# A change to a kernel

A Trainium2 kernel in raw Bass. Each change is traced through the code before it is run; then its result is given, and at the end why.

## The inputs

From the reference program:

~~~python
D_MODEL = 1024
BATCH = 1
SEQ = 128
DEPTH = 2
DEC_BATCH = 1
DEC_SEQ = 128
PAST_LEN = 128
GRID_W = 64
D_CONV = 512
N_HEADS = 8
HEAD_DIM = 64
V_DIM = 2 * HEAD_DIM
ATTN_W = N_HEADS * V_DIM
AXIS_DIM = HEAD_DIM // 2
ROPE_BASE = 10000.0
Q_BLOCK = 128
D_FF = 2816
N_EXPERTS = 8
TOP_K = 2
D_FF_EXPERT = 1408
N_DENSE = (DEPTH + 1) // 2
N_MOE = DEPTH // 2
ALPHA = (2 * DEPTH) ** 0.25
BETA = (8 * DEPTH) ** -0.25
LN_EPS = 1e-5
D_IN = 3 * D_CONV + 3 * ATTN_W + 2 * D_MODEL
IN_SPLITS = [D_CONV, 2 * D_CONV, 3 * D_CONV, 3 * D_CONV + ATTN_W, 3 * D_CONV + 2 * ATTN_W,
             3 * D_CONV + 3 * ATTN_W, 3 * D_CONV + 3 * ATTN_W + D_MODEL]
kernel_name = 'hybrid_diffusion_conv_diffattn_step'
_drawn_inputs = setup_inputs
def setup_inputs(seed: int = 0) -> dict:
    key = jax.random.key(seed)
    ks = iter(jax.random.split(key, 40))
    def nrm(shape, scale):
        return jax.random.normal(next(ks), shape, jnp.float32) * scale
    d = D_MODEL
    return {
        'x_prompt': nrm((BATCH, SEQ, d), 1.0),
        'x_sample': nrm((DEC_BATCH, DEC_SEQ, d), 1.0),
        'cache_k': nrm((DEC_BATCH, DEPTH, N_HEADS, PAST_LEN, V_DIM), 1.0),
        'cache_v': nrm((DEC_BATCH, DEPTH, N_HEADS, PAST_LEN, V_DIM), 1.0),
        'c': nrm((DEC_BATCH, d), 1.0),
        'c_ctx': nrm((d,), 1.0),
        'ln_in_g': 1.0 + nrm((d,), 0.02),
        'ln_in_b': nrm((d,), 0.02),
        'ada_w': nrm((DEPTH, d, 6 * d), 0.5 * d ** -0.5),
        'ada_b': nrm((DEPTH, 6 * d), 0.02),
        'w_in': nrm((DEPTH, d, D_IN), d ** -0.5),
        'conv_w': nrm((DEPTH, 3, D_CONV), 0.5),
        'conv_b': nrm((DEPTH, D_CONV), 0.02),
        'w_conv_out': nrm((DEPTH, D_CONV, d), D_CONV ** -0.5),
        'lam_q1': nrm((DEPTH, HEAD_DIM), 0.1),
        'lam_k1': nrm((DEPTH, HEAD_DIM), 0.1),
        'lam_q2': nrm((DEPTH, HEAD_DIM), 0.1),
        'lam_k2': nrm((DEPTH, HEAD_DIM), 0.1),
        'subln_g': 1.0 + nrm((DEPTH, V_DIM), 0.02),
        'w_attn_out': nrm((DEPTH, ATTN_W, d), ATTN_W ** -0.5),
        'w_out': nrm((DEPTH, d, d), BETA * d ** -0.5),
        'ln1_g': 1.0 + nrm((DEPTH, d), 0.02),
        'ln1_b': nrm((DEPTH, d), 0.02),
        'ln2_g': 1.0 + nrm((DEPTH, d), 0.02),
        'ln2_b': nrm((DEPTH, d), 0.02),
        'ffn_w_gate': nrm((N_DENSE, d, D_FF), d ** -0.5),
        'ffn_w_up': nrm((N_DENSE, d, D_FF), d ** -0.5),
        'ffn_w_down': nrm((N_DENSE, D_FF, d), BETA * D_FF ** -0.5),
        'moe_router': nrm((N_MOE, d, N_EXPERTS), d ** -0.5),
        'moe_w_gate': nrm((N_MOE, N_EXPERTS, d, D_FF_EXPERT), d ** -0.5),
        'moe_w_up': nrm((N_MOE, N_EXPERTS, d, D_FF_EXPERT), d ** -0.5),
        'moe_w_down': nrm((N_MOE, N_EXPERTS, D_FF_EXPERT, d), BETA * D_FF_EXPERT ** -0.5),
    }
def setup_inputs(seed=0):
    import zlib
    import numpy as np
    out = dict(_drawn_inputs(seed))
    spreads = {}
    factors = {'ln_in_b': 2.677,
     'conv_b': 31.312,
     'lam_q1': 7.013,
     'lam_k1': 8.0,
     'lam_q2': 6.765,
     'lam_k2': 8.0,
     'subln_g': 39.687,
     'ln_in_g': 2.774}
    for name, (base, spread) in spreads.items():
        noise = np.random.default_rng([zlib.crc32(name.encode()), seed]).standard_normal(out[name].shape)
        drawn = base * np.exp(spread * noise) if base else spread * noise
        out[name] = __import__('jax').numpy.asarray(drawn.astype(out[name].dtype))
    for name, factor in factors.items():
        out[name] = (out[name] * factor).astype(out[name].dtype)
    return out
~~~

## The kernel

This version passes the check below. Parts that the changes do not touch are left out, as marked.

~~~python
import math
from contextlib import ExitStack
import concourse.bass as bass
from concourse import mybir
F32 = mybir.dt.float32
F32R = mybir.dt.float32r
ALU = mybir.AluOpType
ACT = mybir.ActivationFunctionType
AX_X = mybir.AxisListType.X
P = 128
D = 1024
KD = D // P
T = 128
G = 2
DEPTH = 2
D_CONV = 512
KC = D_CONV // P
HEADS = 8
HD = 64
VD = 2 * HD
FF = 1408
KF = FF // P
NE = 8
DENSE_PARTS = 2816 // FF
COL = 512
D_IN = 6656
IN_BLOCKS = D_IN // COL
ADA_BLOCKS = 6 * D // COL
# ... lines 29 to 37 stand in the diff
EPS = 1e-5
SCALE = HD ** -0.5
SLOTS = 3
PARTS = 4
UNIT = 1024
# ... lines 43 to 45 left out
JOBS = HEADS * G
IDLE = 8
PASSES = NE + 3
B_GB, B_GC, B_U, B_Q, B_K, B_V, B_GCONV, B_GATTN = 0, 1, 2, 3, 5, 7, 9, 11
# ... lines 50 to 53 left out
def program(nc, a, out):
    with ExitStack() as ctx:
        def sb(name, shape, dt=F32):
            return ctx.enter_context(nc.sbuf_tensor(name, shape, dt))
        def sem(name):
            return ctx.enter_context(nc.semaphore(name))
        raw = sb("raw", [P, SLOTS, PARTS * UNIT])
# ... lines 61 to 68 left out
        cache = sb("cache", [P, 2, HEADS, VD])
        vecT = sb("vecT", [P, P])
        biasT = sb("biasT", [P, P])
        ident = sb("ident", [P, P])
        ada_rows = sb("ada_rows", [P, 2, COL])
        ada_sums = sb("ada_sums", [P, 4, G * QUAD])
        cond = sb("cond", [P, G, KD])
        cond_st = sb("cond_st", [P, KD, 32 + G * (QUAD - 1)])
        adaT = sb("adaT", [P, DEPTH, 6, KD, G])
# ... lines 78 to 101 left out
        one_hot = sb("one_hot", [P, G, NE])
        before = sb("before", [P, P])
        all_ones = sb("all_ones", [P, P])
        over = sb("over", [P, 5, NE])
        wide = sb("wide", [P, 3, 2 * NE])
# ... lines 107 to 113 left out
        qkT = sb("qkT", [P, 2, 3 * T])
        bank = [ctx.enter_context(nc.psum_tensor(f"bank{i}", [P, COL], F32)) for i in range(8)]
        x_rows = nc.dram_tensor("x_rows", [(PASSES + 1) * P, D], F32, kind="Internal").ap()
        gate_rows = nc.dram_tensor("gate_rows", [2 * DEPTH, G, D], F32, kind="Internal").ap()
        y_rows = nc.dram_tensor("y_rows", [PASSES * P, D], F32, kind="Internal").ap()
        flat = work[:, :, :].rearrange("p b n -> p (b n)")
        xhat_at = [flat[:, b * 1024:(b + 2) * 1024].rearrange("p (g d) -> p g d", g=G) for b in (B_GB, B_V, B_GCONV, B_V)]
        modulated = flat[:, B_Q * 1024:(B_Q + 2) * 1024].rearrange("p (g k t) -> p g k t", g=G, k=KD)
        gate_bc = [[flat[:, b * 1024:(b + 1) * 1024] for b in bs] for bs in ((B_K, B_K + 1), (B_U, B_GATTN + 1))]
        h = flat[:, B_GCONV * 1024:B_GCONV * 1024 + G * FF].rearrange("p (g f) -> p g f", g=G)
        tokens = flat[:, B_K * 1024:(B_K + 2) * 1024].rearrange("p (g d) -> p g d", g=G)
        slot_no = cache[:, 0, 0, :]
# ... lines 126 to 147 left out
        QK, ADA, PO = 2, 3, 5
# ... lines 149 to 161 left out
        raw_in = [[sem(f"raw_in{i}_{u}") for u in range(2)] for i in range(SLOTS)]
# ... lines 163 to 178 left out
        c_t, silu_ok, cond_zero, ada_sum, ada_out = (
            sem(n) for n in ("c_t", "silu_ok", "cond_zero", "ada_sum", "ada_out"))
# ... lines 181 to 183 left out
        ada_cols, ada_kept, coef_ok = sem("ada_cols"), sem("ada_kept"), sem("coef_ok")
        xhat_t, mod_act, mod_dve, mod_hi, mod_ok = (sem(n) for n in ("xhat_t", "mod_act", "mod_dve", "mod_hi", "mod_ok"))
# ... lines 186 to 191 left out
        j_s0 = sem("j_s0")
# ... lines 193 to 198 stand in the diff
        back_sel, back_t, back_ok, rows_summed, back_mm = (
            sem(n) for n in ("back_sel", "back_t", "back_ok", "rows_summed", "back_mm"))
        slot_mm, slot_ok = sem("slot_mm"), sem("slot_ok")
        scaled_ok, rstd_ok, diag_ok, fin_mm, fin_ok = (sem(n) for n in ("scaled_ok", "rstd_ok", "diag_ok", "fin_mm", "fin_ok"))
        rows_go = sem("rows_go")
        xt_t, xt_ok, mask_ok, pos_mm, plan_ok, rows_ok = (sem(n) for n in ("xt_t", "xt_ok", "mask_ok", "pos_mm", "plan_ok", "rows_ok"))
# ... lines 205 to 208 left out
        Q_LAYER = (IN_BLOCKS + 5) // SLOTS
# ... lines 210 to 233 left out
        def quads(l):
# ... lines 235 to 241 stand in the diff
                return ()
# ... lines 243 to 249 stand in the diff
                return None
            return quad_done(l, tick - 2) if quad_done(l, tick - 2) is not None else quad_done(l, tick - 3)
        def both(n):
            return [("ada", n, 0), ("ada", n, 1)]
        def three(half):
            return [("weights", pos, half) for pos in range(FIRST_POS)]
        def out_halves(i):
            h = 2 * QUAD * OUT_QUAD + 2 * i
            return h, h + 1
# ... lines 259 to 265 stand in the diff
            needed = [(PARTS * (r - 1) + 2 * half + 1, 0, ("weights", turn0[l] * SLOTS + r, half))
                      for r in range(Q_LAYER * SLOTS) for half in range(2)]
            for tick in range(TICKS):
                needed += [(tick, 1 + n % 2, ("ada", n // 2, n % 2)) for n in halves_at(l, tick)]
# ... lines 270 to 279 left out
        place = {entry: i for i, entry in enumerate(stream)}
        RAW0 = DEPTH * ADA_BLOCKS // SLOTS
        def seat(i):
            return i // 2 % SLOTS, i % 2, i // (2 * SLOTS) + 1
        def first_home(i, half):
# ... lines 285 to 287 left out
            r, part, turn = seat(place["ada", i, half])
# ... lines 289 to 301 left out
        def cut(kind, unit):
# ... lines 303 to 305 left out
            first = 2 if chunks > 2 else 1
            return (0, first * n) if unit % 2 == 0 else (first * n, (chunks - first) * n)
        ORDER_IN = [B_Q, B_K, B_V, B_Q + 1, B_K + 1, B_V + 1] + list(range(B_GB, B_Q)) + list(range(B_GCONV, IN_BLOCKS))
# ... lines 309 to 426 left out
        def _(pool):
            n_self = [0]
            def then(ins):
                n_self[0] += 1
                ins.then_inc(pool_s, 1)
                pool.wait_ge(pool_s, n_self[0])
# ... lines 433 to 460 left out
            def load_ln(n):
                g, b = [(a["ln_in_g"], a["ln_in_b"]), (a["ln1_g"][0], a["ln1_b"][0]), (a["ln2_g"][0], a["ln2_b"][0]),
                        (a["ln1_g"][1], a["ln1_b"][1]), (a["ln2_g"][1], a["ln2_b"][1])][n]
                pool.dma_start(ln_gb[n][:, 0, :], g.unsqueeze(0).to_broadcast([P, D])).then_inc(ld_ln, 16)
                pool.dma_start(ln_gb[n][:, 1, :], b.unsqueeze(0).to_broadcast([P, D])).then_inc(ld_ln, 16)
            pool.wait_ge(ada_sum, 6)
            load_ln(0)
            pool.wait_ge(ada_sum, 2 * QUAD)
# ... lines 469 to 477 left out
            for l in range(DEPTH):
                if l:
                    pool.wait_ge(j_sq, JOBS * l)
                for i, name in enumerate(("lam_q1", "lam_k1", "lam_q2", "lam_k2")):
                    pool.dma_start(lamv[:, i, :], a[name][l].unsqueeze(0).to_broadcast([P, HD])).then_inc(ld_lam, 16)
                pool.wait_ge(in_out0, IN_BLOCKS * l + 1)
                pool.dma_start(cache[:, 0], a["cache_k"][0, l].rearrange("h t d -> t h d")).then_inc(ld_cache, 16)
                pool.dma_start(cache[:, 1], a["cache_v"][0, l].rearrange("h t d -> t h d")).then_inc(ld_cache, 16)
                pool.wait_ge(in_out0, IN_BLOCKS * l + 6)
                for i, (b0, o) in enumerate(((B_K, out[2]), (B_V, out[3]))):
                    for half in range(2):
                        pool.dma_start(o[0, l, 4 * half:4 * half + 4].rearrange("h t d -> t h d"),
                                       blk(b0 + half, 0).rearrange("p (h d) -> p h d", h=4)).then_inc(kv_kept, 16)
# ... lines 491 to 501 stand in the diff
                        pool.dma_start(gate_bc[n % 2][g], gate_rows[n, g:g + 1, :].to_broadcast([P, D])).then_inc(gate_in[n % 2], 16)
                if l == 0:
# ... lines 504 to 508 left out
                        pool.dma_start(x_rows[i * P:(i + 1) * P, :], x_slot).then_inc(rows_zero, 16)
# ... lines 510 to 521 stand in the diff
                g = i // 2
                then(pool.tensor_tensor(x[:, g, :], x[:, g, :] if i % 2 else xhat_at[3][:, g, :], ln_gb[3][:, i % 2, :],
# ... lines 524 to 533 left out
        def _(act):
            act_n = [0]
            def then(ins):
                act_n[0] += 1
                ins.then_inc(act_s, 1)
                act.wait_ge(act_s, act_n[0])
            def hi(q, s, units=range(PARTS), kind=FULL):
                for unit in units:
                    at, n = cut(kind, unit)
                    r, half, turn = ring(q, s, unit // 2)
                    if unit % 2 == 0:
                        act.wait_ge(raw_in[r][half], turn * 16)
                    act.wait_ge(parts_free, q * (PARTS * SLOTS) + (PARTS * s + unit + 1))
                    at += half * 2 * UNIT
                    nc.scalar.activation(w_hi[:, unit, 0:n], raw[:, r, at:at + n], ACT.Copy).then_inc(hi_done, 1)
# ... lines 549 to 551 left out
            def ln_scale(n, g):
# ... lines 553 to 555 left out
                for half in range(2):
                    at = slice(half * COL, (half + 1) * COL)
# ... lines 558 to 565 left out
            def modulated_hi(n, g, half):
# ... lines 567 to 569 left out
                at = slice(4 * half, 4 * half + 4)
                nc.scalar.activation(xT_hi[:, at, g, :], modulated[:, g, at, :], ACT.Copy).then_inc(mod_hi, 1)
# ... lines 572 to 593 left out
            def ada_copy(i):
                act.wait_ge(ada_sum, 2 * GROUPS[i][1])
                if i >= 2:
                    act.wait_ge(ada_kept, i if ROWS_AT[i] == ROWS_AT[i - 1] else i - 1)
# ... lines 598 to 604 stand in the diff
                    ahead = j < PER_EXPERT - 1 or not last
# ... lines 606 to 624 left out
            def gathered(p):
# ... lines 626 to 632 stand in the diff
                    if j in (5, 6, 7):
                        c = j - 5
                        k0, k1 = DOWN[c]
                        act.wait_ge(hT_t, (p + DENSE_PARTS) * CHUNKS + (c + 1))
                        nc.scalar.activation(hT_hi[:, k0:k1, 0, :], bank[4 + c % 2][:, 0:(k1 - k0) * T].rearrange("p (k t) -> p k t", t=T),
# ... lines 638 to 643 stand in the diff
                            .then_inc(back_ok, 1)
                    if j == 7 and not last:
                        gathered(p + 1)
                    if j == 8:
                        if last:
                            act.wait_ge(y_kept, 16)
                        else:
                            act.wait_ge(y_sent, p * 16 + 16)
                        multiplied(act, q + j // SLOTS, j % SLOTS, 2)
                        nc.scalar.activation(y_slot[:, 0:COL], bank[6][:, :], ACT.Copy).then_inc(y_ok, 1)
                    if ahead:
                        hi(nq, ns, (2, 3), n)
                    if j == 7 and last:
                        for g in range(G):
                            act.wait_ge(y_in[0][g], 16)
                            nc.scalar.activation(best_y[0][:, g, :], best_y[0][:, g, :], ACT.Copy, scale=rs[:, 3, g:g + 1])\
                                .then_inc(y_gated, 1)
                    if j == 8:
                        multiplied(act, q + j // SLOTS, j % SLOTS)
                        nc.scalar.activation(y_slot[:, COL:2 * COL], bank[7][:, :], ACT.Copy).then_inc(y_ok, 1)
                    if j == 4 and last:
                        act.sem_inc(rows_go, 1)
                    for c in {1: (0, 1), 4: (2,)}.get(j, ()):
                        n = WIDE[c]
                        multiplied(act, q + j // SLOTS, j % SLOTS)
                        nc.scalar.activation(h[:, 0, c * COL:c * COL + n], bank[2 + c % 2][:, 0:n], ACT.Silu).then_inc(g_silu, 1)
            act.wait_ge(rows_clear, 1)
            act.dma_start(c_rows[0:KD, :], a["c_ctx"].rearrange("(n p) -> n p", p=P)).then_inc(ld_c, 16)
            act.dma_start(c_rows[KD:2 * KD, :], a["c"][0].rearrange("(n p) -> n p", p=P)).then_inc(ld_c, 16)
            act.dma_start(bias_rows[0:DEPTH * 6 * KD, :], a["ada_b"].rearrange("l (n p) -> (l n) p", p=P)).then_inc(ld_first, 16)
            for i, name in enumerate(("ln_in_g", "ln_in_b")):
                act.dma_start(bias_rows[B_LN + i * KD:B_LN + (i + 1) * KD, :], a[name].rearrange("(n p) -> n p", p=P)).then_inc(ld_first, 16)
# ... lines 676 to 681 left out
            nc.scalar.activation(cond[:, :, :], bank[7][:, 0:2 * KD].rearrange("p (g k) -> p g k", g=G), ACT.Silu).then_inc(silu_ok, 1)
            act.wait_ge(silu_ok, 1)
            act.wait_ge(cond_zero, 1)
            at = G * (QUAD - 1)
            nc.scalar.activation(cond_st[:, :, at:at + G], cond[:, :, :].rearrange("p g k -> p k g"), ACT.Copy).then_inc(silu_ok, 1)
            def first_unit_hi(n):
                pos, unit = first_unit(n)
                r, half, turn = seat(place["weights", pos, unit // 2])
# ... lines 690 to 694 left out
                c0 = (2 * half + unit % 2) * UNIT
# ... lines 696 to 714 left out
            for l in range(DEPTH):
# ... lines 716 to 756 left out
                def heads_std(half):
                    act.wait_ge(j_sq, JOBS * l + JOBS // 2 * (half + 1))
                    at = slice(JOBS // 2 * half, JOBS // 2 * (half + 1))
# ... lines 760 to 766 left out
                def merged_turned(l, some):
                    for i in some:
                        act.wait_ge(m_t, 4 * l + i + 1)
# ... lines 770 to 808 left out
                hi(q0 + 1, 2, (0, 1))
# ... lines 810 to 815 stand in the diff
                if l == 0:
                    for e in range(DENSE_PARTS):
                        expert(q0 + e * Q_EXPERT, e, e + 1 == DENSE_PARTS)
# ... lines 819 to 826 stand in the diff
                            .then_inc(xt_ok, 1)
# ... lines 828 to 838 stand in the diff
                        one_pass(p * Q_EXPERT + q0, p, False)
                    one_pass(last_pass * Q_EXPERT + q0, last_pass, True)
# ... lines 841 to 844 left out
                    nc.scalar.activation(before[:, :], ident[:, :], ACT.Copy, scale=rstd[:, 0:1]).then_inc(diag_ok, 1)
                    for half in range(2):
                        act.wait_ge(fin_mm, half + 1)
                        nc.scalar.activation(x[:, 0, half * COL:(half + 1) * COL], bank[4 + half][:, :], ACT.Copy).then_inc(fin_ok, 1)
        @block.vector
        def _(dve):
            dve_n = [0]
            V = nc.vector
            def then(ins):
                dve_n[0] += 1
                ins.then_inc(dve_s, 1)
                dve.wait_ge(dve_s, dve_n[0])
            def lo(q, s, units=range(PARTS), kind=FULL):
                for unit in units:
                    at, n = cut(kind, unit)
# ... lines 860 to 880 left out
            def modulated_rests(n, g, half):
                dve.wait_ge(mod_hi, 2 * (G * (n - 1) + g) + half + 1)
                at = slice(4 * half, 4 * half + 4)
                V.tensor_tensor(xT_lo[:, at, g, :], modulated[:, g, at, :], xT_hi[:, at, g, :].bitcast(F32), ALU.subtract)\
                    .then_inc(mod_ok, 1)
            def residual_norm(n, q):
# ... lines 887 to 891 left out
                def added(g, half):
                    at = slice(half * COL, (half + 1) * COL)
# ... lines 894 to 982 left out
            def first_tokens():
# ... lines 984 to 986 left out
                dve.wait_ge(slot_ok, 1)
# ... lines 988 to 990 left out
            def gates():
# ... lines 992 to 995 left out
            def places():
                dve.wait_ge(pos_mm, 2)
# ... lines 998 to 1004 stand in the diff
                    late = 1 if i == 0 else 0
                    then(V.tensor_tensor(to, wide[:, i, NE - late:2 * NE - late],
                                         wide[:, i, NE - late - step:2 * NE - late - step], ALU.add))
                then(V.tensor_scalar(off, rank, float(P), -float(P), ALU.mult, ALU.add))
                then(V.scalar_tensor_tensor(out=off, in0=iota[:, :], scalar=-float(P), in1=off, op0=ALU.mult, op1=ALU.add))
# ... lines 1010 to 1017 left out
                V.tensor_scalar(row_no[:, :, :], row_f[:, :, :], float(NE * P), None, ALU.add).then_inc(rows_ok, 1)
            def passes():
# ... lines 1020 to 1022 left out
                for i in range(PASSES - NE):
                    then(V.scalar_tensor_tensor(out=chosen, in0=rank, scalar=float(i), in1=wide[:, 0, NE:2 * NE], op0=ALU.is_equal, op1=ALU.mult))
                    then(V.tensor_tensor_reduce(out=junk, in0=chosen, in1=iota[:, :], scale=1.0, scalar=float(NE), op0=ALU.mult,
                                                op1=ALU.add, accum_out=plan_f[:, NE + i:NE + i + 1]))
                then(V.tensor_copy(plan[:, :], plan_f[:, :]))
# ... lines 1028 to 1033 stand in the diff
                    V.tensor_tensor(xT_lo[:, 4 * i:4 * i + 4, 0, :], four(bank[i]),
                                    xT_hi[:, 4 * i:4 * i + 4, 0, :].bitcast(F32), ALU.subtract).then_inc(gx_ok, 1)
            def back_selected():
                dve.wait_ge(slot_ok, 1)
# ... lines 1038 to 1043 left out
            def one_pass(q, p, last, between={}):
                for j in range(PER_EXPERT):
                    nq, ns, n = q + (j + 1) // SLOTS, (j + 1) % SLOTS, (PASS_KINDS + [FULL])[j + 1]
                    ahead = j < PER_EXPERT - 1 or not last
                    if j in (5, 6, 7):
                        c = j - 5
                        k0, k1 = DOWN[c]
                        dve.wait_ge(hT_hi_ok, (p + DENSE_PARTS) * CHUNKS + (c + 1))
                        V.tensor_tensor(hT_lo[:, k0:k1, 0, :], bank[4 + c % 2][:, 0:(k1 - k0) * T].rearrange("p (k t) -> p k t", t=T),
                                        hT_hi[:, k0:k1, 0, :].bitcast(F32), ALU.subtract).then_inc(hT_ok, 1)
                    if ahead:
                        lo(nq, ns, (0, 1), n)
                    if j == 7 and not last:
                        gathered(p + 1)
                    if ahead:
                        lo(nq, ns, (2, 3), n)
                    if j == 0 and last:
                        back_selected()
                    if j in between:
                        between[j]()
                    for c in {3: (0, 1), 5: (2,)}.get(j, ()):
                        n = WIDE[c]
                        multiplied(dve, q + j // SLOTS, j % SLOTS)
                        dve.wait_ge(g_silu, (p + DENSE_PARTS) * CHUNKS + (c + 1))
                        hc = h[:, 0, c * COL:c * COL + n]
                        V.tensor_tensor(hc, hc, bank[c % 2][:, 0:n], ALU.mult).then_inc(h_ok, 1)
            def expert_residual_norm(n):
                dve.wait_ge(gate_in[n % 2], 16 * G * (n // 2 + 1))
# ... lines 1072 to 1077 left out
                for g in range(G):
                    for half in range(2):
                        dve.wait_ge(back_mm, 2 * g + half + 1)
                        at = slice(half * COL, (half + 1) * COL)
# ... lines 1082 to 1087 left out
                for g in range(G):
# ... lines 1089 to 1097 left out
                    for half in range(2):
                        at = slice(half * COL, (half + 1) * COL)
# ... lines 1100 to 1123 left out
            def ada_keep(i, cols):
                ada_summed(i, cols)
                b0, b1 = GROUPS[i]
                l, v = b0 // ADA_BLOCKS, b0 % ADA_BLOCKS // 2
                bias = biasT[:, 4 * b0:4 * b1].rearrange("p (b c) -> p b c", c=4).unsqueeze(3).to_broadcast([P, b1 - b0, 4, G])
                then(V.tensor_tensor(adaT[:, l, v:v + (b1 - b0) // 2, :, :].rearrange("p v (h c) g -> p (v h) c g", h=2),
                                     ada_sums[:, :, 0:G * (b1 - b0)].rearrange("p c (b g) -> p b c g", g=G), bias, ALU.add))
                dve.sem_inc(ada_kept, 1)
# ... lines 1132 to 1223 left out
            for l in range(DEPTH):
# ... lines 1225 to 1359 left out
                def merged_rests(some):
                    for i in some:
                        dve.wait_ge(m_hi, 4 * l + i + 1)
                        at = (slice(None), slice(4 * (i // 2), 4 * (i // 2) + 4), i % 2, slice(None))
                        V.tensor_tensor(xT_lo[at], four(bank[i % 2]), xT_hi[at].bitcast(F32), ALU.subtract).then_inc(m_ok, 1)
# ... lines 1365 to 1375 left out
                if l == 0:
                    dve.wait_ge(ada_cols, group_of(OUT_QUAD) + 1)
# ... lines 1378 to 1384 left out
                else:
# ... lines 1386 to 1388 left out
                    gathered(0, (0,))
# ... lines 1390 to 1396 stand in the diff
                    one_pass(last_pass * Q_EXPERT + q0, last_pass, True)
                    expert_residual_norm(3)
        @block.tensor
        def _(pe):
# ... lines 1401 to 1408 left out
            def idle_products(n, b=2):
                for i in range(n):
                    ins = pe.matmul(bank[b][:, :], idle[:, 0:P], idle[:, :], start=i == 0, stop=i == n - 1)
                return ins
# ... lines 1413 to 1442 left out
            def rows(q, s, outs, lhs_hi, lhs_lo, k0, k1, start, stop):
                first = cut((1, k1 - k0), 0)[1]
                for unit in range(PARTS):
                    unit_ready(q, s, unit)
                    c0, c1 = (k0, k0 + first) if unit % 2 == 0 else (k0 + first, k1)
# ... lines 1448 to 1465 left out
            def rows_by_group(q, s, lhs_hi, lhs_lo, k0, k1):
                first = cut((1, k1 - k0), 0)[1]
                for g in range(G):
                    for unit in range(PARTS):
                        if g == 0:
                            unit_ready(q, s, unit)
                        c0, c1 = (k0, k0 + first) if unit % 2 == 0 else (k0 + first, k1)
# ... lines 1473 to 1479 left out
            def transpose_xhat(n, g):
                for k in range(KD):
                    if k % 4 == 0:
                        pe.wait_ge(xhat_ok, 2 * (G * n + g) + k // 4 + 1)
                    ins = pe.transpose(bank[4 * g + k // 4][:, (k % 4) * T:(k % 4 + 1) * T],
                                       xhat_at[n][:, g, k * P:(k + 1) * P], ident[:, :])
                    if k % 4 == 3:
# ... lines 1487 to 1493 stand in the diff
                ins.then_inc(gate_t, 1)
            def expert(q, ec, start, last, norm):
# ... lines 1496 to 1503 left out
                for j in range(2 * CHUNKS):
# ... lines 1505 to 1517 left out
                    else:
                        if c:
                            pe.wait_ge(hT_ok, ec * CHUNKS + c)
                        if j == 1 and norm is not None:
                            pe.wait_ge(ada_kept, LN_GROUP[norm] + 1)
# ... lines 1523 to 1539 left out
            def one_pass(q, p, first, last):
                hc = (p + DENSE_PARTS) * CHUNKS
                def transpose_h(c):
                    k0, k1 = DOWN[c]
                    pe.wait_ge(h_ok, hc + (c + 1))
                    for k in range(k0, k1):
                        ins = pe.transpose(bank[4 + c % 2][:, (k - k0) * T:(k - k0 + 1) * T], h[:, 0, k * P:(k + 1) * P], ident[:, :])
                    ins.then_inc(hT_t, 1)
                for j in range(2 * CHUNKS):
                    if j < 4:
                        if j < 2:
                            pe.wait_ge(gx_ok, p * 2 + j + 1)
                        k0 = 4 * (j % 2)
                        row_units(q + j // SLOTS, j % SLOTS, bank[2 - j // 2 * 2:4 - j // 2 * 2], xT_hi, xT_lo, k0, k0 + 4, k0 == 0, k0 > 0)
                    else:
                        if j == 4:
                            pe.wait_ge(g_silu, hc + 1)
# ... lines 1557 to 1562 stand in the diff
                        for g in range(G):
                            ins = pe.transpose(bank[5][:, g * P:(g + 1) * P], last_sel[:, g, :], ident[:, :])
                        ins.then_inc(back_t, 1)
                    if j == 4 and last:
                        pe.wait_ge(back_ok, 1)
                    if j in (4, 5):
                        transpose_h(j - 4)
                for d, (k0, k1) in enumerate(DOWN):
                    j = 2 * CHUNKS + d
                    pe.wait_ge(hT_ok, hc + (d + 1))
                    if d == 0 and not first:
                        pe.wait_ge(y_ok, p * 2)
                    row_units(q + j // SLOTS, j % SLOTS, bank[6:8], hT_hi, hT_lo, k0, k1, d == 0, d == CHUNKS - 1)
                    if d == 0:
                        transpose_h(CHUNKS - 1)
                        if not last:
                            pe.wait_ge(g_silu, hc + CHUNKS)
                            gather(p + 1)
# ... lines 1581 to 1583 left out
            pe.wait_ge(ld_c, 32)
# ... lines 1585 to 1599 stand in the diff
                pe.wait_ge(ada_out, i + 1)
                for c in range(4):
                    ins = pe.transpose(cols[:, c * P:(c + 1) * P], ada_rows[:, ROWS_AT[i], c * P:(c + 1) * P], ident[:, :])
                ins.then_inc(ada_cols, 1)
# ... lines 1604 to 1614 left out
            def first_halves(i):
                at, w = G * (QUAD - 1 - i), COL // 2
                for half in range(2):
                    tile, landed, count = first_home(i, half)
                    if i and half == 0:
                        pe.wait_ge(ada_out, i)
                    pe.wait_ge(landed, count)
# ... lines 1622 to 1628 left out
            pe.transpose(bank[6][:, P:2 * P], bias_rows, ident[:, :]).then_inc(vec_t, 1)
# ... lines 1630 to 1636 left out
            for n in range(FIRST_UNITS):
                pos, unit = first_unit(n)
                first_multiplied(n)
                if n == FIRST_POS:
                    pe.wait_ge(ld_vec, 16 * N_VEC)
                    pe.transpose(bank[2][:, P:2 * P], vec_rows, ident[:, :]).then_inc(vec_t, 1)
# ... lines 1643 to 1649 left out
            for l in range(DEPTH):
# ... lines 1651 to 1748 left out
                def turn_merged(some):
                    for i in some:
                        pe.wait_ge(merged, 2 * l + i // 2 + 1)
                        if i == 0:
                            pe.wait_ge(gate_row, l + 1)
# ... lines 1754 to 1756 left out
                        ins.then_inc(m_t, 1)
# ... lines 1758 to 1781 left out
                for unit in rows(q0 + 1, 1, ACC, xT_hi, xT_lo, 0, 4, True, False):
# ... lines 1783 to 1788 stand in the diff
                rows_by_group(q0 + 1, 2, xT_hi, xT_lo, 4, 8)
# ... lines 1790 to 1799 stand in the diff
                else:
                    def routed(g, half):
                        pe.wait_ge((mod_act, mod_dve)[half], G * 2 + g + 1)
                        for k in range(4 * half, 4 * half + 4):
                            ins = pe.matmul(bank[2][:, g * NE:(g + 1) * NE], modulated[:, g, k, :], r_raw[:, k, :],
# ... lines 1805 to 1816 left out
                    routed(1, 1).then_inc(r_col, 1)
# ... lines 1818 to 1833 stand in the diff
                    pe.wait_ge(sel_ok, 1)
                    for k in range(KD):
                        for g in range(G):
                            ins = pe.matmul(bank[k // 4][:, (k % 4) * T:(k % 4 + 1) * T], tokens[:, g, k * P:(k + 1) * P],
                                            first_sel[:, g, :], start=g == 0, stop=g == G - 1)
# ... lines 1839 to 1844 stand in the diff
                    with pe.Fori(1, last_pass) as p:
                        one_pass(p * Q_EXPERT + q0, p, False, False)
                    one_pass(last_pass * Q_EXPERT + q0, last_pass, False, True)
# ... lines 1848 to 1856 left out
                    pe.wait_ge(ld_ln, 32 * (2 * DEPTH + 1))
# ... lines 1858 to 1893 left out
~~~

## The check

Each version is built for the chip and then run in the instruction-level simulator with its race detector on. The run must end, and the outputs must be finite and agree with the reference within bounds. A version can fail by a data race, a semaphore race, a deadlock, NaN or inf, wrong values, a read of memory that it has not written, or a refusal by the build. The simulator fills memory that was never written with NaN and refuses most reads of bytes that still belong to an earlier tile.

## Change 1, to the kernel above

~~~diff
--- before.py
+++ after.py
@@ -29,9 +29,10 @@
 QUAD = 4
 FIRST = 4
 FIRST_POS = 3
-GROUPS = [(i, i + 1) for i in range(FIRST)] + [(4 * i, 4 * i + 4) for i in range(1, 4)] + [(16, 18), (18, 20), (20, 24)]
+GROUPS = [(i, i + 1) for i in range(FIRST)] + [(4 * i, 4 * i + 4) for i in range(1, 4)] + [(16, 18), (18, 20), (20, 22), (22, 24)]
 LN_GROUP = {1: 7, 2: 8}
-ROWS_AT = (0, 1, 0, 1, 0, 1, 1, 1, 1, 0)
+ROWS_AT = (0, 1, 0, 1, 0, 1, 1, 1, 1, 0, 1)
+LATE = 22
 OUT_QUAD = 3
 WIDE = (COL, COL, FF - 2 * COL)
 ALPHA = (2 * DEPTH) ** 0.25
@@ -193,6 +194,15 @@
         osd_ok, on_ok, oT_t, oT_hi, oT_ok = (sem(n) for n in ("osd_ok", "on_ok", "oT_t", "oT_hi", "oT_ok"))
         merged, m_t, m_hi, m_ok = (sem(n) for n in ("merged", "m_t", "m_hi", "m_ok"))
         gate_t, gate_row, gate_kept = sem("gate_t"), sem("gate_row"), sem("gate_kept")
+        late_in = [sem(f"late_in{i}") for i in range(4)]
+        spare = [ada_rows[:, 0, :], ada_rows[:, 1, :], qkT[:, :, :].rearrange("p y n -> p (y n)")[:, 0:COL],
+                 cache[:, 0, 3:7, :].rearrange("p h d -> p (h d)")]
+        late_home = [[flat[:, b * 1024:(b + 2) * 1024]] for b in (B_GCONV, B_GATTN)] + [
+            [flat[:, B_U * 1024:(B_U + 1) * 1024], cache[:, 1, :, :].rearrange("p h d -> p (h d)")], spare]
+        def late_part(i, j):
+            pieces = late_home[i]
+            each = 4 // len(pieces)
+            return pieces[j // each][:, j % each * COL:(j % each + 1) * COL]
         gate_in = [sem("gate_in0"), sem("gate_in1")]
         g_silu, h_ok, hT_t, hT_hi_ok, hT_ok = (sem(n) for n in ("g_silu", "h_ok", "hT_t", "hT_hi_ok", "hT_ok"))
         sel_ok, sel_half = sem("sel_ok"), sem("sel_half")
@@ -235,7 +245,7 @@
             return (1, 2) if l == 0 else (5,)
         def group_of(quad):
             return quad + FIRST - 1 if quad < 4 else quad + FIRST
-        PAIRS_AT = (tuple(range(12, 36, 3)), (6, 14, 22, 30))
+        PAIRS_AT = (tuple(range(12, 36, 3)), (8, 22))
         OUT_PAIRS_AT = (1, 1, 2, 1)
         def halves_at(l, tick):
             if tick not in PAIRS_AT[l]:
@@ -243,7 +253,7 @@
             h = 2 * QUAD * quads(l)[0] + 2 * PAIRS_AT[l].index(tick)
             return h, h + 1
         def quad_done(l, tick):
-            ends = [h for h in halves_at(l, tick) if h % (2 * QUAD) == 2 * QUAD - 1]
+            ends = [h for h in halves_at(l, tick) if h + 1 == 2 * GROUPS[group_of(h // (2 * QUAD))][1]]
             return group_of(ends[0] // (2 * QUAD)) if ends else None
         def quad_turned(l, tick):
             if tick % 2 == 1:
@@ -259,7 +269,8 @@
         early = both(1) + [("ada", 2, 0)]
         stream = both(0) + three(0) + [("ada", 2, 1)] + three(1) + both(3)
         N_FIRST = len(stream)
-        EMPTY_AT = [Q_LAYER * SLOTS + 2 * i + 1 for i in range(len(early))]
+        late_halves = range(2 * LATE, 2 * DEPTH * ADA_BLOCKS)
+        EMPTY_AT = [Q_LAYER * SLOTS + 2 * i + 1 for i in range(len(early) + len(late_halves))]
         for l in range(DEPTH):
             if l:
                 stream += [("ada", n // 2, n % 2) for n in range(36, 40)]
@@ -491,11 +502,12 @@
                 pool.wait_ge(conv_t, KC * (l + 1))
                 load_ln(2 * l + 1)
                 pool.wait_ge(gate_row, l + 1)
-                pool.dma_start(gate_rows[2 * l:2 * l + 2].rearrange("n g (k d) -> k n g d", d=P),
-                               ada_rows[0:KD, 0, :].rearrange("k (n g d) -> k n g d", n=2, d=P)).then_inc(gate_kept, 16)
+                gates = 2 - l
+                pool.dma_start(gate_rows[2 * l:2 * l + gates].rearrange("n g (k d) -> k n g d", d=P),
+                               ada_rows[0:KD, 0, 0:gates * G * P].rearrange("k (n g d) -> k n g d", n=gates, d=P)).then_inc(gate_kept, 16)
                 pool.wait_ge(gate_kept, 16 * (l + 1))
                 pool.wait_ge(kv_kept, 64 * (l + 1))
-                for n in (2 * l, 2 * l + 1):
+                for n in range(2 * l, 2 * l + gates):
                     if n % 2:
                         pool.wait_ge(merged, 2 * l + 2)
                     for g in range(G):
@@ -510,12 +522,29 @@
                     for p in range(NE - 1, PASSES):
                         pool.dma_start(y_rows[p * P:(p + 1) * P, :], x_slot).then_inc(rows_zero, 16)
                     pool.wait_ge(rows_zero, 16 * (PASSES + 1 + PASSES - (NE - 1)))
+            def late_load(i):
+                n, half = divmod(late_halves[i], 2)
+                k = 4 // len(late_home[i])
+                for at, tile in enumerate(late_home[i]):
+                    r0 = (half * 4 + at * k) * P
+                    src = a["ada_w"][1][r0:r0 + k * P, (n - ADA_BLOCKS) * COL:(n - ADA_BLOCKS + 1) * COL]
+                    pool.dma_start(tile.rearrange("p (k n) -> p k n", n=COL), src.rearrange("(k p) n -> p k n", p=P))\
+                        .then_inc(late_in[i], 16)
+            pool.wait_ge(m_t, 4 * DEPTH)
+            for i in range(len(late_home)):
+                late_load(i)
             pool.wait_ge(rows_ok, 1)
             for g in range(G):
                 pool.wait_ge(xt_ok, 2 * g + 2)
                 for i in range(2):
                     pool.indirect_dma_start(x_rows, bass.IndirectOffsetOnAxis(ap=row_no[:, i, g:g + 1], axis=0),
                                             tokens[:, g, :], None).then_inc(x_sent, 16)
+            pool.wait_ge(gate_row, DEPTH + 1)
+            pool.dma_start(gate_rows[3].rearrange("g (k d) -> k g d", d=P),
+                           ada_rows[0:KD, 0, G * P:2 * G * P].rearrange("k (g d) -> k g d", d=P)).then_inc(gate_kept, 16)
+            pool.wait_ge(gate_kept, 16 * (DEPTH + 1))
+            for g in range(G):
+                pool.dma_start(gate_bc[1][g], gate_rows[3, g:g + 1, :].to_broadcast([P, D])).then_inc(gate_in[1], 16)
             pool.wait_ge(ld_ln, 32 * 2 * DEPTH)
             for i in range(2 * G):
                 pool.wait_ge(gx_t, i + 2)
@@ -598,7 +627,8 @@
                 nc.scalar.activation(ada_rows[:, ROWS_AT[i], :], bank[ADA][:, :], ACT.Copy).then_inc(ada_out, 1)
             def gates_in_rows(l):
                 act.wait_ge(gate_t, l + 1)
-                nc.scalar.activation(ada_rows[0:KD, 0, :], bank[0][0:KD, :], ACT.Copy).then_inc(gate_row, 1)
+                at = slice(0, (2 - l) * G * P)
+                nc.scalar.activation(ada_rows[0:KD, 0, at], bank[0][0:KD, at], ACT.Copy).then_inc(gate_row, 1)
             def expert(q, ec, last):
                 for j in range(PER_EXPERT):
                     nq, ns, n = q + (j + 1) // SLOTS, (j + 1) % SLOTS, (KINDS + [FULL])[j + 1]
@@ -626,7 +656,7 @@
                 for i in range(2):
                     act.wait_ge(gx_t, p + 1)
                     nc.scalar.activation(xT_hi[:, 4 * i:4 * i + 4, 0, :], four(bank[i]), ACT.Copy).then_inc(gx_hi, 1)
-            def one_pass(q, p, last):
+            def one_pass(q, p, last, first=False):
                 for j in range(PER_EXPERT):
                     nq, ns, n = q + (j + 1) // SLOTS, (j + 1) % SLOTS, (PASS_KINDS + [FULL])[j + 1]
                     ahead = j < PER_EXPERT - 1 or not last
@@ -638,6 +668,9 @@
                                              ACT.Copy).then_inc(hT_hi_ok, 1)
                     if ahead:
                         hi(nq, ns, (0, 1), n)
+                    if j == 4 and first:
+                        act.wait_ge(gate_t, DEPTH + 1)
+                        nc.scalar.activation(ada_rows[0:KD, 0, G * P:2 * G * P], bank[5][0:KD, 0:G * P], ACT.Copy).then_inc(gate_row, 1)
                     if j == 2 and last:
                         act.wait_ge(back_t, 1)
                         nc.scalar.activation(last_selT, bank[5][:, 0:G * P].rearrange("p (g t) -> p g t", g=G), ACT.Copy)\
@@ -810,6 +843,9 @@
                 merged_turned(l, (2, 3))
                 if l == 0:
                     ada_copy(group_of(OUT_QUAD))
+                else:
+                    act.wait_ge(slot_mm, 1)
+                    nc.scalar.activation(slot_no, bank[2][:, P:2 * P], ACT.Copy).then_inc(slot_ok, 1)
                 hi(q0 + 1, 2, (2, 3))
                 q0 += 2
                 to_next(2 * l + 1, q0)
@@ -819,8 +855,6 @@
                     nc.scalar.activation(sd[:, G:G + 1], eps_c[:, 0:1], ACT.Sqrt)
                     to_next(2, turn0[1])
                 else:
-                    act.wait_ge(slot_mm, 1)
-                    nc.scalar.activation(slot_no, bank[3][:, P:2 * P], ACT.Copy).then_inc(slot_ok, 1)
                     for i, b in enumerate((6, 7, 4, 5)):
                         act.wait_ge(xt_t, i + 1)
                         nc.scalar.activation(tokens[:, i // 2, i % 2 * COL:(i % 2 + 1) * COL], bank[b][:, :], ACT.Copy)\
@@ -828,11 +862,12 @@
                     hi(q0, 0, (2, 3))
                     act.wait_ge(r_max, 1)
                     nc.scalar.activation(rs[:, 2, :], rs[:, 2, :], ACT.Exp).then_inc(r_exp, 1)
+                    ada_copy(len(GROUPS) - 1)
                     act.sem_inc(y_sent, 16)
                     for i, picked in enumerate((sel_half, gx_t)):
                         act.wait_ge(picked, 1)
                         nc.scalar.activation(xT_hi[:, 4 * i:4 * i + 4, 0, :], four(bank[i]), ACT.Copy).then_inc(gx_hi, 1)
-                    one_pass(q0, 0, False)
+                    one_pass(q0, 0, False, True)
                     act.wait_ge(plan_ok, 1)
                     last_pass = act.value_load(plan[0:1, 0:1], min_val=NE - 1, max_val=PASSES - 1)
                     with act.Fori(1, last_pass) as p:
@@ -998,7 +1033,7 @@
                 E = lambda i: rt[:, i, :, :]
                 ov, rank, off, chosen, junk = (over[:, i, :] for i in range(5))
                 V.tensor_copy(E(2), bank[2][:, 64:64 + G * NE].rearrange("p (g e) -> p g e", g=G))
-                then(V.tensor_scalar(wide[:, 0, NE:2 * NE], bank[3][:, 0:NE], float(T), None, ALU.is_gt))
+                then(V.tensor_scalar(wide[:, 0, NE:2 * NE], bank[6][:, 0:NE], float(T), None, ALU.is_gt))
                 V.tensor_scalar(E(3), E(2), float(T), None, ALU.is_ge)
                 for i, to in ((0, wide[:, 1, NE:2 * NE]), (1, wide[:, 2, NE:2 * NE]), (2, rank)):
                     step = (1, 2, 4)[i]
@@ -1028,6 +1063,10 @@
                 dve.sem_inc(plan_ok, 1)
                 then(V.tensor_scalar(off[:, 0:1], plan_f[:, 0:1], -float(P), float(NE * P + 1), ALU.mult, ALU.add))
                 then(V.tensor_scalar(last_rel[:, :, :], row_f[:, :, :], off[:, 0:1], None, ALU.add))
+            def late_kept():
+                i = len(GROUPS) - 1
+                dve.wait_ge(ada_cols, i + 1)
+                ada_keep(i, bank[4][:, :])
             def gathered(p, halves=range(2)):
                 for i in halves:
                     dve.wait_ge(gx_hi, p * 2 + (i + 1))
@@ -1390,7 +1429,7 @@
                     lo(q0, 0, (2,))
                     gathered(0, (1,))
                     lo(q0, 0, (3,))
-                    one_pass(q0, 0, False, {2: passes, 4: gates})
+                    one_pass(q0, 0, False, {1: late_kept, 2: passes, 4: gates})
                     last_pass = dve.value_load(plan[0:1, 0:1], min_val=NE - 1, max_val=PASSES - 1)
                     with dve.Fori(1, last_pass) as p:
                         one_pass(p * Q_EXPERT + q0, p, False)
@@ -1487,7 +1526,7 @@
                         ins.then_inc(xhat_t, 1)
             def gates_turned(l):
                 pe.wait_ge(ada_kept, (FIRST + 2, FIRST + 6)[l])
-                for i in range(2):
+                for i in range(2 - l):
                     for g in range(G):
                         ins = pe.matmul(bank[0][0:KD, (G * i + g) * P:(G * i + g + 1) * P], adaT[:, l, 2 + 3 * i, :, g], ident[:, :],
                                         start=True, stop=True)
@@ -1557,6 +1596,15 @@
                         if j == 5:
                             pe.wait_ge(h_ok, hc + 1)
                         columns(q + j // SLOTS, j % SLOTS, range(PARTS), [bank[2 - j % 2 * 2][:, 0:WIDE[-1]]], WIDE[-1])
+                    if j == 0 and first:
+                        ada_turn(len(GROUPS) - 1, bank[4][:, :])
+                    if j == 3 and first:
+                        pe.wait_ge(ada_kept, len(GROUPS))
+                        for g in range(G):
+                            ins = pe.matmul(bank[5][0:KD, g * P:(g + 1) * P], adaT[:, 1, 5, :, g], ident[:, :], start=True, stop=True)
+                        ins.then_inc(gate_t, 1)
+                    if j == 5 and first:
+                        pe.wait_ge(gate_row, DEPTH + 1)
                     if j == 1 and last:
                         pe.wait_ge(back_sel, 1)
                         pe.wait_ge(hT_ok, hc)
@@ -1585,15 +1633,22 @@
             pe.transpose(bank[7][:, 0:P], c_rows, ident[:, :]).then_inc(c_t, 1)
             def ada_half(h):
                 b, half = h // 2, h % 2
-                (r, seat_half, turn), v = seat(place["ada", b, half]), b % QUAD
+                v = b % QUAD
+                if b < LATE:
+                    r, seat_half, turn = seat(place["ada", b, half])
+                    tiles = [raw[:, r, (4 * seat_half + j) * COL:(4 * seat_half + j + 1) * COL] for j in range(4)]
+                    landed, count = raw_in[r][seat_half], turn * 16
+                else:
+                    i_late = h - 2 * LATE
+                    tiles = [late_part(i_late, j) for j in range(4)]
+                    landed, count = late_in[i_late], 16 * len(late_home[i_late])
                 i = [b0 <= b < b1 for b0, b1 in GROUPS].index(True)
                 if b == GROUPS[i][0] and half == 0 and b:
                     pe.wait_ge(ada_out, i)
-                pe.wait_ge(raw_in[r][seat_half], turn * 16)
+                pe.wait_ge(landed, count)
                 at = G * (QUAD - 1 - v)
                 for j in range(4):
-                    c0 = 2 * seat_half * UNIT + j * COL
-                    ins = pe.matmul(bank[ADA][32 * j:32 * j + 32, :], cond_st[:, 4 * half + j, at:at + 32], raw[:, r, c0:c0 + COL],
+                    ins = pe.matmul(bank[ADA][32 * j:32 * j + 32, :], cond_st[:, 4 * half + j, at:at + 32], tiles[j],
                                     start=b == GROUPS[i][0] and half == 0, stop=b == GROUPS[i][1] - 1 and half == 1)
                 ins.then_inc(ada_sum, 1)
             def ada_turn(i, cols):
@@ -1783,6 +1838,9 @@
                     if unit == 1:
                         turn_merged((2, 3))
                         out_pair(3)
+                if l:
+                    pe.matmul(bank[2][:, P:2 * P], all_ones[:, :], before[:, :], start=True, stop=False)
+                    pe.matmul(bank[2][:, P:2 * P], all_ones[:, :], ident[:, :], start=False, stop=True).then_inc(slot_mm, 1)
                 pe.wait_ge(m_ok, 4 * l + 4)
                 if l == 0:
                     ada_turn(group_of(OUT_QUAD), bank[2][:, :])
@@ -1790,10 +1848,9 @@
                 q0 += 2
                 transpose_xhat(2 * l + 1, 0)
                 if l:
-                    pe.matmul(bank[3][:, P:2 * P], all_ones[:, :], before[:, :], start=True, stop=False)
-                    pe.matmul(bank[3][:, P:2 * P], all_ones[:, :], ident[:, :], start=False, stop=True).then_inc(slot_mm, 1)
-                if l:
-                    idle_products(IDLE)
+                    for n_half in late_halves[0:2]:
+                        ada_half(n_half)
+                    pe.wait_ge(slot_ok, 1)
                 if l == 0:
                     for e in range(DENSE_PARTS):
                         expert(q0 + e * Q_EXPERT, e, e == 0, e == DENSE_PARTS - 1, None if e else 1)
@@ -1818,16 +1875,17 @@
                     tokens_turned(0, 1)
                     tokens_turned(1, 0)
                     tokens_turned(1, 1)
-                    idle_products(IDLE, 0)
+                    for n_half in late_halves[2:4]:
+                        ada_half(n_half)
                     pe.wait_ge(mask_ok, 1)
                     for i, terms in enumerate((((before, 0),), ((all_ones, 0), (before, 1)))):
                         for t, (m, g) in enumerate(terms):
                             ins = pe.matmul(bank[2][:, 64 + i * NE:64 + (i + 1) * NE], m[:, :], one_hot[:, g, :],
                                             start=t == 0, stop=t == len(terms) - 1)
                     ins.then_inc(pos_mm, 1)
-                    pe.wait_ge(slot_ok, 1)
+                    pe.wait_ge(xt_ok, 2)
                     for g in range(G):
-                        ins = pe.matmul(bank[3][:, 0:NE], all_ones[:, :], one_hot[:, g, :], start=g == 0, stop=g == G - 1)
+                        ins = pe.matmul(bank[6][:, 0:NE], all_ones[:, :], one_hot[:, g, :], start=g == 0, stop=g == G - 1)
                     ins.then_inc(pos_mm, 1)
                     idle_products(3, 0)
                     pe.wait_ge(xt_ok, 2 * G)
@@ -1839,6 +1897,7 @@
                         if k == KD // 2 - 1:
                             ins.then_inc(sel_half, 1)
                     ins.then_inc(gx_t, 1)
+                    pe.wait_ge(ada_out, len(GROUPS))
                     one_pass(q0, 0, True, False)
                     pe.wait_ge(plan_ok, 1)
                     last_pass = pe.value_load(plan[0:1, 0:1], min_val=NE - 1, max_val=PASSES - 1)
~~~

### Trace

1. The diff in order.
 - Constants: GROUPS ends (20,22),(22,24); ROWS_AT gains an 11th entry, 1; LATE = 22.
 - Names: semaphores `late_in[0..3]`, `spare`, `late_home`, `late_part`; they touch `flat` blocks 2, 9 to 12, `cache`, `ada_rows`, `qkT`.
 - Schedule: PAIRS_AT[1] = (8, 22), `quad_done`, and EMPTY_AT with 3 + 4 entries.
 - Pool: layer 1 sends one gate, then four `late_load`s, and later the gate_rows[3] round trip.
 - ACT: `gates_in_rows` narrows, the slot copy moves to bank 2 and earlier, `ada_copy(10)` is added, pass 0 gets a gate copy.
 - DVE: `places` reads bank 6; `late_kept` reads bank 4.
 - PE: `gates_turned` narrows, pass 0 gets `ada_turn` and gate products, `ada_half` gets late tiles, slot products move to bank 2, idle products are replaced, the count goes to bank 6, and there is a wait on `ada_out`.

2. Group indices. Quad 5 gives `group_of(5)` = 9, so (20,22). In layer 1, tick 8 gives halves 40, 41 and tick 22 gives 42, 43. `quad_done` tests 43 + 1 == 2*22, true only at tick 22, and `quad_turned` at tick 24 finds it. Layer 0: half 15 gives 16 == 2*8, half 23 gives 24 == 2*12. Halves 44 to 47 are exactly `late_halves`. No block is lost or done twice.

3. Does the raw ring still line up? Of 48 ada halves, 3 are early and 4 are late, with 7 empties. 48 − 7 + 7 = 48 matches RAW0 = 24*2/6 = 8 turns. EMPTY_AT runs 19, 21, ..., 31. The insertion lines 270–279 are left out, but the printed total is preserved.

4. Contents of the late loads. i=0: h=44, block 22, half 0, k=4, rows 0..511, columns 10*512. i=1: rows 512..1023. i=2: block 23, two pieces, rows 0..255 and 256..511. i=3: four pieces of 128 rows from 512 to 1023. `late_part(2, 3)` is pieces[1], columns 512:1024, agreeing with chunk 3. Waits are 16*1, 16*1, 16*2, 16*4; each is the full total of that half's own semaphore.

5. Are the homes free when Pool writes? Pool waits `m_t` ≥ 8, so all four layer-1 merged transposes are done, and those waited `merged` = 4. Blocks 9, 10 (gconv) and 11, 12 (gattn) have served their merge inputs by then, and block 2 (u) the convolution. xhat_at[2] at block 9 belongs to the norm before layer 1; the current norm uses xhat_at[3], blocks 7, 8. `modulated` is 3, 4 and `tokens` 5, 6: disjoint. `slot_no` is cache[:,0,0], outside rows 3:7. Aliases in lines 126–147 are left out.

6. `ada_rows` as a home. Its row 0 held the layer-1 gate; Pool waits `gate_kept` 32 inside the loop, so that DMA has finished reading before the load. Row 1 held group 8 and row 0 group 9; `gates_turned(1)` waits `ada_kept` 10, meaning both were turned and kept. The chain reaches Pool through `gate_row`. The later overwrite of row 1 by `ada_copy(10)` waits `ada_sum` ≥ 48, after every late product.

7. Who reuses the other homes? `h[:, 0]` covers columns 9216..10623, inside late half 0. ACT writes it at pass 0, j=1 after `multiplied`, a PE event later than `ada_half(44)`. gate_bc[1] is blocks 2 and 12, rewritten by Pool only after `gate_row` ≥ 3, which follows gate products that follow all late products. Ordered.

8. Late accumulation in bank 3. `ada_half(44)` waits `ada_out` ≥ 10; start is at b=22 half 0, stop at b=23 half 1. v = 2, 3 gives windows at = 2, 0, in range; group (18,20) has the same v. Does anything start bank 3 in between? The slot products have gone to bank 2 and the count to bank 6, the printed routing uses bank 2, and gather(0) uses banks 0, 1. Pass 0 j=0 writes banks 2 and 3, but PE waits `ada_out` ≥ 11 first. Closed.

9. Bank 2 for the slot. Start then accumulate, columns 128:256; ACT copies after `slot_mm`. PE waits `slot_ok` before routing writes to bank 2, so the collision with ACT's read is closed. Between them `transpose_xhat(3, 0)` uses banks 0 and 1. Layer 0 used bank 2 for `ada_turn` at this same place, ahead of the same `rows_by_group`, so its accumulators lie elsewhere. Could ACT's wait block PE? PE reaches `slot_mm` after unit products already prepared and before `m_ok`; ACT has issued merged (2, 3) beforehand. No cycle.

10. Bank 6 for counts. Tokens go to banks 6, 7, 4, 5; `xt_ok` ≥ 2 means 6 and 7 are copied. DVE reads bank 6 after `pos_mm` 2. PE next writes it at the first down product, after `hT_ok`, which DVE raises after `places`. Closed.

11. Pass 0 in order. PE j=0: `ada_turn(10, bank[4])`, bank 4 having been copied out by `xt_ok` ≥ 4. DVE j=1: waits `ada_cols` 11, keeps v=5, raises `ada_kept` to 11. PE j=3 waits 11, then writes bank 5 columns 0..255 and `gate_t` 3. ACT j=4 copies to `ada_rows[0:KD, 0, 256:512]`, `gate_row` 3. PE j=5 waits 3 before `transpose_h(1)` rewrites bank 5; `transpose_h(0)` on bank 4 at j=4 follows the `ada_kept` wait.

12. Does that deadlock? DVE j=1 has only prepared tile 2, which needs PE through j=1, past `ada_turn`. PE j=3 uses tile 3, prepared by ACT and DVE in j=2. ACT at j=4 first prepares the first units of tile 5, needing PE at j=4, past the gate products. PE at j=5 then waits on a copy ACT can reach. Before pass 0, ACT's `ada_copy(10)` needs late halves 2 and 3, which Pool queued before waiting `rows_ok`. No cycle.

13. Gate counts. gate_in[0] receives 32 for n=0 and 32 for n=2; gate_in[1] 32 in layer 0 and 32 late. `expert_residual_norm(3)` waits 16*2*2 = 64. `gate_kept` runs 16, 32, 48, each waited before the next. Pool waiting `gate_row` 3 before its `gx_t` loop delays only later x work, since gather(0) reads `tokens` directly. Pool has already issued the `x_rows` sends.

14. Legality. Late operands are SBUF fp32 tiles of 512 columns; outputs start at partitions 32j; DMAs touch SBUF and DRAM only; four semaphores are added, no tensors. The product into bank5[0:KD] has the shape used by `gates_turned`.

15. Forecast. The riskiest access is the late load into reused rows of `flat`, `ada_rows`, `qkT` and `cache`; `pool.wait_ge(m_t, 4 * DEPTH)` and `gate_kept` close the writers before it, `ada_sum` 48 and `multiplied` those after it. No printed line gives a failure; what remains is an alias or stream detail in left-out lines. A pass is expected.

Verdict before the run: it passes the check (chance of passing: 77 in 100).

### Result

The version passed the check. It also gave the right result on a Trainium2 chip.

## Why change 1 passed

A near version failed with a data race:

~~~text
PsumBankConflict: PSUM bank conflict (core 0): PE WRITE(bank2) and the earlier Activation READ(bank2) both use PSUM bank 2, partitions 0-31, and nothing orders them: the earlier instruction is Activation instruction #530 and engine PE is only synchronized with Activation instructions through #525.
Prior Instruction I-2164 : ACT Activation wait:S[slot_mm]>=1 out=[dt.float32@cache_set:[[2048, 128], [1, 128]]] in=[dt.float32@bank2_set+128:[[512, 128], [1, 128]], 0, 1, 0] func=ActivationFunctionType.Copy  update:S[slot_ok]++1
[cut]
~~~

From that version to this one:

~~~diff
--- before.py
+++ after.py
@@ -844,4 +844,7 @@
                 if l == 0:
                     ada_copy(group_of(OUT_QUAD))
+                else:
+                    act.wait_ge(slot_mm, 1)
+                    nc.scalar.activation(slot_no, bank[2][:, P:2 * P], ACT.Copy).then_inc(slot_ok, 1)
                 hi(q0 + 1, 2, (2, 3))
                 q0 += 2
@@ -853,6 +856,4 @@
                     to_next(2, turn0[1])
                 else:
-                    act.wait_ge(slot_mm, 1)
-                    nc.scalar.activation(slot_no, bank[2][:, P:2 * P], ACT.Copy).then_inc(slot_ok, 1)
                     for i, b in enumerate((6, 7, 4, 5)):
                         act.wait_ge(xt_t, i + 1)
@@ -1033,5 +1034,5 @@
                 ov, rank, off, chosen, junk = (over[:, i, :] for i in range(5))
                 V.tensor_copy(E(2), bank[2][:, 64:64 + G * NE].rearrange("p (g e) -> p g e", g=G))
-                then(V.tensor_scalar(wide[:, 0, NE:2 * NE], bank[2][:, 96:96 + NE], float(T), None, ALU.is_gt))
+                then(V.tensor_scalar(wide[:, 0, NE:2 * NE], bank[6][:, 0:NE], float(T), None, ALU.is_gt))
                 V.tensor_scalar(E(3), E(2), float(T), None, ALU.is_ge)
                 for i, to in ((0, wide[:, 1, NE:2 * NE]), (1, wide[:, 2, NE:2 * NE]), (2, rank)):
@@ -1838,4 +1839,7 @@
                         turn_merged((2, 3))
                         out_pair(3)
+                if l:
+                    pe.matmul(bank[2][:, P:2 * P], all_ones[:, :], before[:, :], start=True, stop=False)
+                    pe.matmul(bank[2][:, P:2 * P], all_ones[:, :], ident[:, :], start=False, stop=True).then_inc(slot_mm, 1)
                 pe.wait_ge(m_ok, 4 * l + 4)
                 if l == 0:
@@ -1845,8 +1849,7 @@
                 transpose_xhat(2 * l + 1, 0)
                 if l:
-                    pe.matmul(bank[2][:, P:2 * P], all_ones[:, :], before[:, :], start=True, stop=False)
-                    pe.matmul(bank[2][:, P:2 * P], all_ones[:, :], ident[:, :], start=False, stop=True).then_inc(slot_mm, 1)
                     for n_half in late_halves[0:2]:
                         ada_half(n_half)
+                    pe.wait_ge(slot_ok, 1)
                 if l == 0:
                     for e in range(DENSE_PARTS):
@@ -1881,7 +1884,7 @@
                                             start=t == 0, stop=t == len(terms) - 1)
                     ins.then_inc(pos_mm, 1)
-                    pe.wait_ge(slot_ok, 1)
+                    pe.wait_ge(xt_ok, 2)
                     for g in range(G):
-                        ins = pe.matmul(bank[2][:, 96:96 + NE], all_ones[:, :], one_hot[:, g, :], start=g == 0, stop=g == G - 1)
+                        ins = pe.matmul(bank[6][:, 0:NE], all_ones[:, :], one_hot[:, g, :], start=g == 0, stop=g == G - 1)
                     ins.then_inc(pos_mm, 1)
                     idle_products(3, 0)
~~~

The change could most easily have broken at PSUM bank 2. The slot products now go to `bank[2][:, P:2 * P]`, ACT reads them there, and PE later writes other columns of the same bank for routing. The PSUM skill page says that a TensorE write and a ScalarE read of one bank and quadrant collide even at disjoint columns, so a wait is needed between them.

The line that supplies it is `pe.wait_ge(slot_ok, 1)`, placed after `ada_half` on `late_halves[0:2]` and before the routing products. ACT raises `slot_ok` on the copy itself, so the read has completed. The copy also moved ahead of `hi(q0 + 1, 2, (2, 3))`, and the slot products ahead of `rows_by_group`.

The near version waited for `slot_ok` only after the first `pos_mm` increment. Its message names the ACT copy, waiting on `slot_mm`, as the earlier instruction, with PE synchronized only through Activation #525 while the copy is #530. The PE write is not named; likely it is a routing product.

The near version also counted into `bank[2][:, 96:96 + NE]`. The passing one uses bank 6, which `pe.wait_ge(xt_ok, 2)` protects. That part alone was not run.

The trace in hindsight. Step 9 decided it: it asked whether ACT's bank-2 read is closed and named `slot_ok` before the routing writes, which is what the near version lacked. Step 10 covered the bank-6 count.

Step 7 is right that "`h[:, 0]` covers columns 9216..10623, inside late half 0". `late_home[0]` is `flat` 9216 to 11263, and 9216 + 1408 − 1 = 10623, but `h` has a second group from 10624 to 12031; it is only `h[:, 0]` that pass code writes, so the words hold. 

Steps 3, 5 and 9 rested partly on left-out lines: the stream insertion, aliases and the layer's accumulator banks. The pass settles those doubts for the simulator; the chip run gave the right result too.

To carry over. When a product moves into a PSUM bank that PE writes again soon, check that PE waits for the reading engine's completion before its next write to any column of that bank.
